# A change to a kernel

A Trainium2 kernel in Tile. Each change is traced through the code before it is run; then its result is given, and at the end why.

## The inputs

From the reference program:

~~~python
D_MODEL = 1024
BATCH = 1
SEQ = 512
DEPTH = 2
N_MIXERS = 2
N_S5_LAYERS = (DEPTH + 1) // 2
N_ATTN_LAYERS = DEPTH // 2
S5_GROUP = 16
S5_GROUPS = D_MODEL // S5_GROUP
S5_STATE = 64
S5_DT_MIN = 1e-3
S5_DT_MAX = 1e-1
S5_EIG_CLIP = -1e-4
ATTN_HEAD_DIM = 64
ATTN_HEADS = D_MODEL // (2 * ATTN_HEAD_DIM)
Q_BLOCK = 128
REL_BUCKETS = 32
REL_MAX_DIST = 128
D_FF = 2816
CONV_WIDTH = 3
NORM_EPS = 1e-6
SUBLN_EPS = 1e-5
kernel_name = "hybrid_s5_diffattn_convffn_encoder"
_drawn_inputs = setup_inputs
def setup_inputs(seed: int = 0) -> dict:
    key = jax.random.key(seed)
    ks = jax.random.split(key, 32)
    nA, nB = N_S5_LAYERS, N_ATTN_LAYERS
    G, P, C = S5_GROUPS, S5_STATE, S5_GROUP
    D, F, dh = D_MODEL, D_FF, ATTN_HEAD_DIM
    nrm = jax.random.normal
    f32 = jnp.float32
    lam_im_base = jnp.pi * jnp.arange(P, dtype=f32)
    return {
        "x": nrm(ks[0], (BATCH, SEQ, D), f32),
        "rel_bias": 0.5 * nrm(ks[1], (REL_BUCKETS, ATTN_HEADS), f32),
        "norm_mix_g": 1.0 + 0.02 * nrm(ks[2], (DEPTH, D), f32),
        "norm_ffn_g": 1.0 + 0.02 * nrm(ks[3], (DEPTH, D), f32),
        "final_norm_g": 1.0 + 0.02 * nrm(ks[4], (D,), f32),
        "s5_lambda_re": -0.5 + 0.01 * nrm(ks[5], (nA, 2, G, P), f32),
        "s5_lambda_im": lam_im_base + 0.01 * nrm(ks[6], (nA, 2, G, P), f32),
        "s5_log_step": jax.random.uniform(ks[7], (nA, 2, G), f32,
                                          minval=math.log(S5_DT_MIN), maxval=math.log(S5_DT_MAX)),
        "s5_b_re": nrm(ks[8], (nA, 2, G, P, C), f32) * (0.5 / C) ** 0.5,
        "s5_b_im": nrm(ks[9], (nA, 2, G, P, C), f32) * (0.5 / C) ** 0.5,
        "s5_c_re": nrm(ks[10], (nA, 2, G, C, P), f32) * (0.5 / P) ** 0.5,
        "s5_c_im": nrm(ks[11], (nA, 2, G, C, P), f32) * (0.5 / P) ** 0.5,
        "s5_d": nrm(ks[12], (nA, D), f32),
        "s5_glu_w": nrm(ks[13], (nA, D, D), f32) * D ** -0.5,
        "s5_glu_b": 0.01 * nrm(ks[14], (nA, D), f32),
        "attn_w_qkv": nrm(ks[15], (nB, D, 3 * D), f32) * D ** -0.5,
        "attn_lambda_q1": 0.1 * nrm(ks[16], (nB, dh), f32),
        "attn_lambda_k1": 0.1 * nrm(ks[17], (nB, dh), f32),
        "attn_lambda_q2": 0.1 * nrm(ks[18], (nB, dh), f32),
        "attn_lambda_k2": 0.1 * nrm(ks[19], (nB, dh), f32),
        "attn_subln_g": 1.0 + 0.02 * nrm(ks[20], (nB, 2 * dh), f32),
        "attn_w_o": nrm(ks[21], (nB, D, D), f32) * D ** -0.5,
        "ffn_w_up": nrm(ks[22], (DEPTH, D, 2 * F), f32) * D ** -0.5,
        "ffn_conv_w": nrm(ks[23], (DEPTH, CONV_WIDTH, 2 * F), f32) * CONV_WIDTH ** -0.5,
        "ffn_conv_b": 0.01 * nrm(ks[24], (DEPTH, 2 * F), f32),
        "ffn_w_down": nrm(ks[25], (DEPTH, F, D), f32) * F ** -0.5,
    }
def setup_inputs(seed=0):
    import zlib
    import numpy as np
    out = dict(_drawn_inputs(seed))
    spreads = {}
    factors = {'norm_ffn_g': 2.976,
     'final_norm_g': 24.284,
     's5_lambda_re': 200.0,
     's5_glu_b': 8.0,
     'attn_subln_g': 84.306,
     'ffn_conv_b': 4.931,
     's5_lambda_im': 24.32,
     's5_log_step': 25.515,
     's5_b_re': 33.728,
     's5_b_im': 33.56,
     's5_c_re': 33.704,
     's5_c_im': 33.4}
    for name, (base, spread) in spreads.items():
        noise = np.random.default_rng([zlib.crc32(name.encode()), seed]).standard_normal(out[name].shape)
        drawn = base * np.exp(spread * noise) if base else spread * noise
        out[name] = __import__('jax').numpy.asarray(drawn.astype(out[name].dtype))
    for name, factor in factors.items():
        out[name] = (out[name] * factor).astype(out[name].dtype)
    return out
~~~

## The kernel

This version passes the check below. Parts that the changes do not touch are left out, as marked.

~~~python
import math
from contextlib import ExitStack
import numpy as np
import concourse.bass as bass
import concourse.tile as tile
from concourse import mybir
from concourse._compat import with_exitstack
F32 = mybir.dt.float32
F32R = mybir.dt.float32r
I32 = mybir.dt.int32
AF = mybir.ActivationFunctionType
ALU = mybir.AluOpType
AX = mybir.AxisListType
PSUM = bass.MemoryType.PSUM
D = 1024
T = 512
NF = 22
# ... lines 18 to 27 left out
C_GLUB, C_MIX1, C_FFN0, C_FFN1, C_FIN, C_CW, C_CB, C_SUB = 0, 8, 16, 24, 32, 40, 304, 392
NVEC = 393
DBG = None
@with_exitstack
def trunk(ctx, tc, xs, xt, sp, bx, cx, sv, vec, lamv, biasw, wglu, wup, wdn, wv, wqk, wo, out):
    nc = tc.nc
    V, S, G, PE, SY = nc.vector, nc.scalar, nc.gpsimd, nc.tensor, nc.sync
    def pool(name, bufs, side=None, space=None):
        kw = dict(name=name, bufs=bufs, reuse_waits="tile")
        if side:
            kw["side"] = side
        if space:
            kw["space"] = space
        return tc.alloc_tile_pool(**kw)
    ctx.enter_context(tc.manual_schedule())
    const = pool("const", 1, "left")
    hup = pool("hup", 1, "left")
    ap_ = pool("arena", 4, "left")
    def arena(dt, shape, name):
        return ap_.tile(shape, dt, tag="A", name=name)
    u = hup.tile([128, 64, 64], F32, tag="hu", name="u")
    s5c = pool("s5c", 1, "left")
# ... lines 50 to 53 left out
    vect = const.tile([128, NVEC], F32, name="vect")
    izp = pool("iz", 1, "left")
    IZ = izp.tile([128, 64, 2, 2, 32], F32, name="IZ")
    syp = pool("syp", 4, "left")
# ... lines 58 to 62 left out
    bxt = arena(F32, [128, 2, 2048], "bxt")
    SY.dma_start(out=spt, in_=sp)
    SY.dma_start(out=svt, in_=sv)
    for i in range(4):
        SY.dma_start(out=u[:, 16 * i:16 * i + 16], in_=xs[:, 1024 * i:1024 * i + 1024])
    SY.dma_start(out=bxt, in_=bx)
    SY.dma_start(out=cxt, in_=cx)
    SY.dma_start(out=vect, in_=vec)
# ... lines 71 to 74 left out
    ident = svt[:, 224:352]
    ones = const.tile([128, 1], F32, name="ones")
    V.memset(ones, 1.0)
    units = [(wglu[i], 2048) for i in range(4)]
    def ffn_units(l):
        us = [(wup[l, j], 2048) for j in range(12)]
        us += [(wdn[l, m], 1408) for m in range(8)]
        us += [(wup[l, j], 2048) for j in range(12, 22)]
        us += [(wdn[l, 8 + m], 1408) for m in range(8)]
        return us
    units += ffn_units(0)
    units += [(wv[i], 1024) for i in range(8)]
    units += [(wqk[h // 2, h % 2], 1024) for h in range(16)]
    units += [(wo[i], 2048) for i in range(4)]
    units += ffn_units(1)
    class WStream:
        def __init__(self):
            self.raw, self.hl, self.nd, self.ns, self.cur = {}, {}, 0, 0, -1
        def dma(self):
            i = self.nd
            if i < len(units):
                src, n = units[i]
                r = self.rawp.tile([128, 2048], F32, tag="raw", name=f"raw{i}")
# ... lines 98 to 130 stand in the diff
        live = list(gens)
        while live:
            for g in list(live):
                try:
                    next(g)
                except StopIteration:
                    live.remove(g)
    ps1 = pool("ps1", 1, space=PSUM)
    sq = arena(F32, [128, 4096], "sq")
    tsc = arena(F32, [128, 4096], "tsc")
    uf = u.rearrange("p g j -> p (g j)")
    nxt = [0]
    def tmp(n=64):
        o = nxt[0]
        nxt[0] += n
        assert nxt[0] <= 4096
        return tsc[:, o:o + n]
    ssp = ps1.tile([128, 512], F32, tag="k", name="ssp", bufs=2)
    for i in range(4):
        S.activation(sq[:, 1024 * i:1024 * i + 1024], uf[:, 1024 * i:1024 * i + 1024], AF.Square)
    for i in range(8):
        PE.matmul(ssp, lhsT=bd, rhs=sq[:, 512 * i:512 * i + 512], start=(i == 0), stop=(i == 7))
    def gain(g0, g1):
        for gi in range(g0, g1):
            S.activation(u[:, gi], u[:, gi], AF.Copy, scale=gnu[:, gi:gi + 1])
    lre, lim, lst = spt[:, 0], spt[:, 1], spt[:, 2]
    def vexp(dst, z):
        n, r, p = tmp(), tmp(), tmp()
        V.tensor_scalar(z, z, -87.0, 88.0, op0=ALU.max, op1=ALU.min)
        yield
        V.tensor_scalar(n, z, LOG2E, MAGIC, op0=ALU.mult, op1=ALU.add)
        yield
        V.tensor_scalar(n, n, MAGIC, None, op0=ALU.subtract)
        yield
        V.scalar_tensor_tensor(r, n, -LN2_HI, z, op0=ALU.mult, op1=ALU.add)
        yield
        V.scalar_tensor_tensor(r, n, -LN2_LO, r, op0=ALU.mult, op1=ALU.add)
        yield
        V.tensor_scalar(p, r, EXP_C[7], None, op0=ALU.mult)
        yield
        for k in range(6, 0, -1):
            V.scalar_tensor_tensor(p, p, EXP_C[k], r, op0=ALU.add, op1=ALU.mult)
            yield
        V.tensor_scalar(r.bitcast(I32), n, 127.0, 8388608.0, op0=ALU.add, op1=ALU.mult)
        yield
        V.scalar_tensor_tensor(dst, p, 1.0, r, op0=ALU.add, op1=ALU.mult)
        yield
    step, mag, ang, nn, rr, sh, cs, sn, zz = (tmp() for _ in range(9))
    nr, den, q1, q2, q3, q4 = (tmp() for _ in range(6))
    def ch_den():
        V.tensor_scalar(lre, lre, -1e-4, None, op0=ALU.min)
        yield
        V.tensor_tensor(q1, lre, lre, op=ALU.mult)
        yield
        V.tensor_tensor(q2, lim, lim, op=ALU.mult)
        yield
        V.tensor_tensor(den, q1, q2, op=ALU.add)
# ... lines 188 to 190 left out
    def ch_ang():
        V.tensor_tensor(ang, step, lim, op=ALU.mult)
        yield
        V.tensor_scalar(nn, ang, 1.0 / (2 * math.pi), MAGIC, op0=ALU.mult, op1=ALU.add)
        yield
        V.tensor_scalar(nn, nn, MAGIC, None, op0=ALU.subtract)
        yield
        V.scalar_tensor_tensor(rr, nn, -TWO_PI_1, ang, op0=ALU.mult, op1=ALU.add)
        yield
        V.scalar_tensor_tensor(rr, nn, -TWO_PI_2, rr, op0=ALU.mult, op1=ALU.add)
        yield
        V.scalar_tensor_tensor(rr, nn, -TWO_PI_3, rr, op0=ALU.mult, op1=ALU.add)
        yield
        V.tensor_scalar(rr, rr, PI_CLAMP, -PI_CLAMP, op0=ALU.min, op1=ALU.max)
        S.activation(sh, rr, AF.Sin, scale=0.5)
        S.activation(sn, rr, AF.Sin)
# ... lines 207 to 210 left out
        V.tensor_tensor(cs, sh, sh, op=ALU.mult)
        yield
        V.tensor_scalar(cs, cs, -2.0, 1.0, op0=ALU.mult, op1=ALU.add)
        yield
    def ch_mag():
        V.tensor_tensor(zz, step, lre, op=ALU.mult)
# ... lines 217 to 223 left out
    FRh = tmp(512).rearrange("p (k d) -> p k d", d=64)
    FIh = tmp(512).rearrange("p (k d) -> p k d", d=64)
    V.tensor_tensor(PRh[:, 1], mag, cs, op=ALU.mult)
    V.tensor_tensor(PIh[:, 1], mag, sn, op=ALU.mult)
    mbuf = [tmp(256) for i in range(4)] + [tmp(64) for i in range(4)]
    def cmul(orr, oi, ar, ai, br, bi, n, alt=0):
# ... lines 230 to 232 left out
        V.tensor_tensor(v[0], ar, br, op=ALU.mult)
        yield
        V.tensor_tensor(v[1], ai, bi, op=ALU.mult)
        yield
        V.tensor_tensor(v[2], ar, bi, op=ALU.mult)
        yield
        V.tensor_tensor(v[3], ai, br, op=ALU.mult)
        yield
        V.tensor_tensor(orr, v[0], v[1], op=ALU.subtract)
        yield
        V.tensor_tensor(oi, v[2], v[3], op=ALU.add)
        yield
    def pk(k, n=1):
        if n == 1:
            return PRh[:, k], PIh[:, k]
        return [x[:, k:k + 1].to_broadcast([128, n, 64]) for x in (PRh, PIh)]
    def ch_f():
        V.tensor_scalar(nr, PRh[:, 1], -1.0, None, op0=ALU.add)
# ... lines 251 to 253 left out
        V.tensor_tensor(q1, nr, lre, op=ALU.mult)
# ... lines 255 to 257 left out
        V.tensor_tensor(q2, nr, lim, op=ALU.mult)
        yield
        V.tensor_tensor(q1, q1, q3, op=ALU.add)
        yield
        V.tensor_tensor(q4, q4, q2, op=ALU.subtract)
# ... lines 263 to 275 left out
    def ftab(g4):
        f = F[g4] = ps1.tile([128, 2, 2, 8, 16], F32, tag="F", name="F", bufs=2)
        for dr in range(2):
            for ti, tab in enumerate((FRh, FIh)):
                src = tab[64 * dr:64 * dr + 64, :, g4 * 16:g4 * 16 + 16]
                if dr == 0:
                    src = src[:, ::-1]
                for ri in range(2):
                    dst = f[64 * ri:64 * ri + 64, dr, ti]
                    sg = 1.0 if ri + ti == 0 else -1.0
                    if g4 == 0 and dr == 1:
                        V.tensor_scalar(dst, src, sg, None, op0=ALU.mult)
                    else:
                        S.mul(dst, src, sg)
# ... lines 290 to 293 left out
    def tok():
        ss, ms, rt = tmp(), tmp(), tmp()
        V.tensor_reduce(ss, ssp.rearrange("p (g j) -> p j g", j=64), axis=AX.X, op=ALU.add)
        V.tensor_scalar(ms, ss, 1.0 / D, 1e-6, op0=ALU.mult, op1=ALU.add)
        rsqrt(rst, ms, rt)
    def unorm(c):
        ub = u[:, 8 * c:8 * c + 8]
        G.tensor_tensor(ub, ub, rst.unsqueeze(1).to_broadcast([128, 8, 64]), op=ALU.mult)
    ddg = vs.tile([128, 16, 16], F32, name="ddg")
    G.tensor_tensor(
        ddg, dq.unsqueeze(2).to_broadcast([128, 16, 16]), dmask.unsqueeze(1).to_broadcast([128, 16, 16]), op=ALU.mult
# ... lines 305 to 309 left out
    def bc(x, d0):
        return x[:, d0:d0 + 8].unsqueeze(2).to_broadcast([128, 8, 8, 16])
    def kbc(tab):
        return tab.rearrange("p k d -> p d k").unsqueeze(3).to_broadcast([128, 8, 8, 16])
# ... lines 314 to 317 left out
    def wbuild():
        for b4 in range(4):
            wt = arena(F32, [128, 2, 16, 8, 16], f"W{b4}")
            W.append(wt)
            for hf in range(2):
                for dr in range(2):
                    d0 = dr * 64 + (2 * b4 + hf) * 8
                    dst = wt[:, dr, hf * 8:hf * 8 + 8]
# ... lines 326 to 361 left out
    for b in range(18):
        p2, dr = divmod(b, 2)
        if b < 16:
            d0 = dr * 64 + p2 * 8
            f = F[p2 // 2]
            fl = (p2 % 2) * 8
# ... lines 368 to 385 left out
        if b < 16:
# ... lines 387 to 399 left out
            if dr == 1:
                kq = vs.tile([128, 2, 2, 128], F32, tag="kq", name="kq", bufs=2)
                S.copy(kq, kps)
# ... lines 403 to 410 left out
            for _ in range(4):
                next(fgen, None)
        if b % 2 == 0 and b >= 2:
            kq = kqs[b // 2 - 1]
            V.tensor_tensor(kq[:, 0, :, 112:128], kq[:, 0, :, 112:128], kq[:, 1, :, 0:16], op=ALU.add)
            V.tensor_tensor(kq[:, 0, :, 112:128], kq[:, 0, :, 112:128], ddg[:, b - 2:b], op=ALU.add)
        if b % 2 == 1 and b >= 3:
            kt(b // 2 - 1, kqs.pop(b // 2 - 1))
        if b == 1:
            chains(cmul(*pk(3), *pk(1), *pk(2), 1), cmul(*pk(5), *pk(1), *pk(4), 1, alt=1))
            chains(cmul(PRh[:, 6:9], PIh[:, 6:9], PRh[:, 2:5], PIh[:, 2:5], *pk(4, 3), 3))
            for dr in range(2):
                for ri in range(2):
                    for tab, src in ((PR, PRh), (PI, PIh)):
                        G.tensor_scalar(tab[64 * ri:64 * ri + 64, :, 64 * dr:64 * dr + 64], src[64 * dr:64 * dr + 64, 1:9],
                                        -1.0 if tab is PI and ri == 0 else 1.0, None, op0=ALU.mult)
            for e in range(2):
                for dr in range(2):
                    rows = slice(64 * dr, 64 * dr + 64)
                    av, iv = (x[rows, 8].rearrange("p (r e) -> p r e", e=2)[:, :, e] for x in (PRh, PIh))
                    for c0, src, sg in ((32 * dr, av, 1.0), (64 + 64 * dr, iv, 1.0), (96 + 64 * dr, iv, -1.0)):
                        G.tensor_scalar(sct[64 * e:64 * e + 64, c0:c0 + 32], src, sg, None, op0=ALU.mult)
    for _ in wgen:
# ... lines 434 to 436 left out
    tp = pool("tp", 1, "left")
    TT = tp.tile([128, 8, 64, 16], F32, name="TT")
    for t in range(8):
        SY.dma_start(out=TT[0:16 * (t + 1), t], in_=KF[16 * (7 - t):128])
        if t < 7:
            SY.dma_start(out=TT[16 * (t + 1):128, t], in_=KB[16:16 * (8 - t)])
    ps2 = pool("ps2", 1, space=PSUM)
    yb = {}
    scp = ps2.tile([128, 512], F32, tag="scp", name="scp", bufs=1)
    S.copy(scp[:, 0:192], sct)
    ARt = scp[:, 0:64].rearrange("p (d r) -> p d r", d=2)
    AIt = scp[:, 64:192].rearrange("p (d i r) -> p d i r", d=2, i=2)
    acc = [ps2.tile([128, 2, 32], F32, tag=f"acc{i}", name=f"acc{i}", bufs=1) for i in range(2)]
    def intra(bk):
        yp = ps2.tile([128, 4, 8, 16], F32, tag="yp", name="yp", bufs=5)
        yb[bk] = yp
        for pl in range(4):
            for e in range(2):
                gi = (bk * 4 + pl) * 2 + e
                PE.matmul(yp[64 * e:64 * e + 64, pl], lhsT=u[:, gi], rhs=TT[:, :, gi], start=(pl == 0), stop=False,
                          skip_group_check=True)
    NB = 5
    ys = [s5c.tile([128, 4, 8, 16], F32, name=f"ys{i}") for i in range(8 - NB)]
    for bk in range(NB, 8):
        intra(bk)
        S.copy(ys[bk - NB], yb.pop(bk))
# ... lines 463 to 467 left out
    def out_half(bk, half, dr):
        yp = yb[bk]
        j0 = 32 * half
        for pl in range(4):
            pr = bk * 4 + pl
            for e in range(2):
                gl = (pr % 8) * 2 + e
                r0 = 64 * e + j0
                PE.matmul(yp[r0:r0 + 32, pl], lhsT=IZ[:, j0:j0 + 32, dr, e, pr], rhs=W[pr // 8][:, dr, gl],
                          start=False, stop=True, skip_group_check=True, tile_position=(0, r0))
    for s in range(64):
        sl = s % 8
        cur = St[:, sl]
        if s < 63:
            if sl == 7:
                Sn = syp.tile([128, 8, 2, 2, 32], F32, tag="yy", name="St")
                nx = Sn[:, 0]
            else:
                Sn = St
                nx = St[:, sl + 1]
            for dr in range(2):
                V.tensor_tensor(acc[dr], cur[:, dr], ARt[:, dr].unsqueeze(1).to_broadcast([128, 2, 32]), op=ALU.mult)
                V.tensor_tensor(scr0[:, dr], cur[:, dr, ::-1], AIt[:, dr], op=ALU.mult)
            for dr in range(2):
                V.tensor_tensor(acc[dr], acc[dr], scr0[:, dr], op=ALU.add)
            for dr in range(2):
                j = s if dr == 0 else 63 - s
                V.tensor_tensor(nx[:, dr], acc[dr], IZ[:, j, dr], op=ALU.add)
        if sl == 7:
            b8 = s - 7
            for dr in range(2):
                for e in range(2):
                    for ri in range(2):
                        src = St[64 * e:64 * e + 64, :, dr, ri]
                        if dr == 0:
                            dst = IZ[64 * ri:64 * ri + 64, b8:b8 + 8, dr, e]
                        else:
                            dst = IZ[64 * ri:64 * ri + 64, 56 - b8:64 - b8, dr, e]
                            src = src[:, ::-1]
                        S.copy(dst, src)
# ... lines 508 to 513 left out
    ws.rawp = pool("raw", 2, "right")
    ws.whl = pool("whl", 2, "right")
    ws.dma()
    ws.dma()
    gx = [None, None]
    def ghl(m):
        i = (m % 4) * 2 + m // 4
        t = gx[i // 4]
        return t[:, i % 4, 0], t[:, i % 4, 1]
    Yt = {}
    def out_fin(bk):
        if bk >= NB:
            yb[bk] = ps2.tile([128, 4, 8, 16], F32, tag="yp", name="yp", bufs=5)
            for pl in range(4):
                pr = bk * 4 + pl
                for dr in range(2):
                    for e in range(2):
                        PE.matmul(yb[bk][64 * e:64 * e + 64, pl], lhsT=IZ[:, :, dr, e, pr],
                                  rhs=W[pr // 8][:, dr, (pr % 8) * 2 + e], start=(pl + dr == 0), stop=True,
                                  skip_group_check=True)
# ... lines 534 to 538 left out
        Y = Yt[bk // 2]
        dst = Y[:, :, (bk % 2) * 4:(bk % 2) * 4 + 4]
        src = yb.pop(bk).rearrange("p r t c -> p t r c")
        if bk >= NB:
            V.tensor_tensor(dst, src, ys[bk - NB].rearrange("p r t c -> p t r c"), op=ALU.add)
        elif bk % 2 == 0:
            S.copy(dst, src)
        else:
            V.tensor_copy(dst, src)
    def gelu(blk):
        Y = Yt.pop(blk)
        if blk % 2 == 0:
            gx[blk // 2] = arena(F32R, [128, 4, 2, 512], f"gx{blk}")
        for e in range(2):
            tr = ps2.tile([128, 64, 8], F32, tag="yp", name="tr", bufs=5)
            for t in range(8):
                PE.transpose(tr[:, :, t], Y[64 * e:64 * e + 64, t].rearrange("p r c -> p (r c)"),
                             ident[64 * e:64 * e + 64, 64 * e:64 * e + 64])
            gt = syp.tile([128, 512], F32, tag="yy", name="gt")
            S.activation(gt, tr.rearrange("p j t -> p (j t)"), AF.Gelu_apprx_tanh)
            ghi, glo = ghl(e * 4 + blk)
            S.activation(ghi, gt, AF.Copy)
            V.tensor_tensor(glo, gt, ghi.bitcast(F32), op=ALU.subtract)
    for blk in range(4):
# ... lines 563 to 565 left out
            gelu(blk - 1)
        if blk == 1:
            ws.split(0)
            ws.split(1)
    gelu(3)
    h = hup.tile([128, 8, 512], F32, tag="hu", name="h")
    for i in range(2):
        SY.dma_start(out=h[:, 4 * i:4 * i + 4], in_=xt[:, 2048 * i:2048 * i + 2048].rearrange("p (m t) -> p m t", t=512))
    ps2.release()
    syp.release()
    izp.release()
    s5c.release()
    xnp = pool("xnp", 1, "left")
    wk = pool("wk", 1, "left")
    xhi = xnp.tile([128, 8, 512], F32R, name="xhi")
    xlo = xnp.tile([128, 8, 512], F32R, name="xlo")
    psd = [None]
    def mm3(ps, wh, wl, xh, xl, first, last):
        PE.matmul(ps, lhsT=wh, rhs=xh, start=first, stop=False)
# ... lines 585 to 616 stand in the diff
    gl = pool("glu", 1, "left")
    lamt = gl.tile([128, 4, 64], F32, name="lamt")
    S.dma_start(out=lamt, in_=lamv)
    lt = gl.tile([128, 2, 64], F32, name="lt")
    lsum = gl.tile([128, 4], F32, name="lsum")
    for i in range(2):
        V.tensor_tensor(lt[:, i], lamt[:, 2 * i], lamt[:, 2 * i + 1], op=ALU.mult)
        V.tensor_reduce(lsum[:, i:i + 1], lt[:, i], axis=AX.X, op=ALU.add)
    S.activation(lsum[:, 2:4], lsum[:, 0:2], AF.Exp)
    nlam = const.tile([128, 1], F32, name="nlam")
    V.tensor_tensor(nlam, lsum[:, 3:4], lsum[:, 2:3], op=ALU.subtract)
    V.tensor_scalar(nlam, nlam, -LAMBDA_INIT, None, op0=ALU.add)
    gsub = const.tile([128, 1], F32, name="gsub")
    V.tensor_scalar(gsub, vect[:, C_SUB:C_SUB + 1], 1.0 - LAMBDA_INIT, None, op0=ALU.mult)
# ... lines 631 to 641 stand in the diff
                o = (ml * 8 + k) * 128
# ... lines 643 to 658 stand in the diff
            G.memset(t[:, 0:514:513], 0.0)
# ... lines 660 to 734 stand in the diff
            ws.split(1)
            for kl in range(2):
                k = un * 2 + kl
                for q in range(4):
                    xh, xl = xhi[:, k, 128 * q:128 * q + 128], xlo[:, k, 128 * q:128 * q + 128]
                    wk_h, wk_l = wh[:, kl * 512:kl * 512 + 512], wl[:, kl * 512:kl * 512 + 512]
                    PE.matmul(vps[q], lhsT=xh, rhs=wk_h, start=(k == 0), stop=False)
                    PE.matmul(vps[q], lhsT=xh, rhs=wk_l, start=False, stop=False)
                    PE.matmul(vps[q], lhsT=xl, rhs=wk_h, start=False, stop=(k == 7))
            if eh == 0 and un == 1:
                rtok = rstd_stat(ssum[0], D, 1e-6)
                rtk = const.tile([128, 4], F32, name="rtk")
                V.tensor_copy(rtk, rtok)
            if eh == 0 and un == 2:
                rbt = rstd_bcast(rtk, D)
        for q in range(4):
            hi, lo = vsl[eh][:, q, 0], vsl[eh][:, q, 1]
# ... lines 752 to 778 stand in the diff
    wop = {}
    def owt(hf, m):
# ... lines 781 to 787 stand in the diff
    def osum(hf, m, ps, ks):
        wh, wl = owt(hf, m)
        for k in ks:
            o = ((m % 4) * 4 + k) * 128
            mm3(ps, wh[:, o:o + 128], wl[:, o:o + 128], ot[hf][:, k, 0], ot[hf][:, k, 1], k == 0, k == 3)
    def oadd(hf, m, ps, first=False):
        V.tensor_tensor(h[:, m], ps, h[:, m], op=ALU.add)
        if hf == 1:
            norm_part(m, C_FFN1, first)
    def ofull(hf, m):
        def f():
            ps = bank("pj", "po")
            osum(hf, m, ps, range(4))
            oadd(hf, m, ps)
        return f
    sc, mxs, pds, biases = {}, {}, {}, {}
    def load_bias(hd):
        biases[hd] = at.tile([128, 896], F32, tag="bias", name="bias", bufs=2)
        SY.dma_start(out=biases[hd], in_=biasw[hd])
    def scores(i):
        hd, q = divmod(i, 4)
        t = qk[hd]
        mx = mxs[i] = at.tile([128, 8], F32, tag="mx", name="mx", bufs=4)
        pss = [bank("sc", "sc") for _ in range(2)]
        for n, (a, b) in enumerate(((0, 2), (0, 3), (1, 2))):
            for c in range(2):
                r = slice(64 * c, 64 * c + 64)
                PE.matmul(pss[c], lhsT=t[r, a, 128 * q:128 * q + 128], rhs=t[r, b], start=(n == 0), stop=(n == 2))
        sc[i] = []
        for c in range(2):
            s = at.tile([128, 512], F32, tag=f"s{c}", name="s", bufs=3 - c)
            V.tensor_tensor_reduce(s, pss[c], biases[hd][:, 384 - 128 * q:896 - 128 * q], op0=ALU.add, op1=ALU.max,
# ... lines 820 to 832 stand in the diff
        pds[i] = s0
    ptt = arena(F32R, [128, 4, 2, 512], "pt")
    def transp(i):
        pd = pds.pop(i)
        q = i % 4
        ps = bank("tr", "ptp").rearrange("p (k t) -> p k t", t=128)
        for kt in range(4):
            PE.transpose(ps[:, kt], pd[:, 128 * kt:128 * kt + 128], ident)
        hi, lo = ptt[:, :, 0, 128 * q:128 * q + 128], ptt[:, :, 1, 128 * q:128 * q + 128]
        S.activation(hi, ps, AF.Copy)
        return lambda: V.tensor_tensor(lo, ps, hi.bitcast(F32), op=ALU.subtract)
    pvs = {}
    def pv(hd):
        ps = bank("pv", "pvp")
        for kt in range(4):
# ... lines 848 to 872 stand in the diff
    fill += [ofull(0, m) for m in range(8)]
    fill = fill[::-1]
    def fl(n=1):
# ... lines 876 to 948 stand in the diff
    xnp.release()
    ws.whl.release()
    ws.rawp.release()
    ap_.release()
    hup.release()
    const.release()
def _buckets():
    rel = np.arange(-511, 512)
    n = np.abs(rel)
    nf = np.maximum(n, 1).astype(np.float32)
    large = 8 + (np.log(nf / np.float32(8)) / np.float32(math.log(128 / 8)) * np.float32(8)).astype(np.int32)
    large = np.minimum(large, 15)
    return np.where(rel > 0, 16, 0) + np.where(n < 8, n, large)
def _layout(i):
    f = np.ascontiguousarray
    a = {k: np.asarray(v) for k, v in i.items()}
    x = a["x"][0]
    r = {}
# ... lines 967 to 998 left out
    vec[:, C_MIX1:C_MIX1 + 8] = cols(a["norm_mix_g"][1])
    vec[:, C_FFN0:C_FFN0 + 8] = cols(a["norm_ffn_g"][0])
    vec[:, C_FFN1:C_FFN1 + 8] = cols(a["norm_ffn_g"][1])
    vec[:, C_FIN:C_FIN + 8] = cols(a["final_norm_g"])
    vec[:, C_CW:C_CW + 264] = cols(a["ffn_conv_w"])
    vec[:, C_CB:C_CB + 88] = cols(a["ffn_conv_b"])
# ... lines 1005 to 1013 left out
    w = a["ffn_w_up"].reshape(2, 8, 128, 2, NF, 128)
    r["wup"] = f(w.transpose(0, 4, 2, 3, 1, 5).reshape(2, NF, 128, 2048))
# ... lines 1016 to 1026 left out
def kernel(**inputs):
# ... lines 1028 to 1037 left out
    return np.ascontiguousarray(y.reshape(128, 8, 512).transpose(2, 1, 0).reshape(1, T, D))
~~~

## The check

Each version is built for the chip and then run in the instruction-level simulator with its race detector on. The run must end, and the outputs must be finite and agree with the reference within bounds. A version can fail by a data race, a semaphore race, a deadlock, NaN or inf, wrong values, a read of memory that it has not written, or a refusal by the build. The simulator fills memory that was never written with NaN and refuses most reads of bytes that still belong to an earlier tile. Tile gives a tile its slot at its first write; tiles of one tag take their slots in the order in which the code first writes them, while other ready work may be reordered; a deadlock over slots is found when the kernel is built. The race detector takes semaphore waits and drains, with what follows from them, as order. Queue order serves between TensorE's matmuls and transposes, except in the row-tile case below; on another engine it does not order a compute instruction's write after an earlier compute instruction's read, whatever the distance. It also counts as data races, when nothing orders them, two engines on one PSUM bank and 32-partition quadrant, reads included; two matmuls from different row tiles of one tiling mode into one bank and quadrant; and two Pool instructions in which different Q7 cores both read or both write the same 16 partitions, the cores being counted from each operand's start partition. A wait on an engine's compute instruction covers its earlier compute instructions. Most reads of SBUF or PSUM bytes last written under another tensor's name are refused, padding included.

## Change 1, to the kernel above

~~~diff
--- before.py
+++ after.py
@@ -98,33 +98,40 @@
                 SY.dma_start(out=r[:, 0:n], in_=src)
                 self.raw[i] = r
                 self.nd += 1
-        def split(self, half):
+        def split(self, half, parts="hl"):
             i = self.ns
             if i >= len(units):
                 return
             n = units[i][1]
-            if half == 0:
+            if half == 0 and "h" in parts:
                 self.hl[i] = (
                     self.whl.tile([128, 2048], F32R, tag="hi", name=f"hi{i}"),
                     self.whl.tile([128, 2048], F32R, tag="lo", name=f"lo{i}"),
                 )
             h0, h1 = (0, n // 256 * 128) if half == 0 else (n // 256 * 128, n)
             hi, lo = self.hl[i]
-            S.activation(hi[:, h0:h1], self.raw[i][:, h0:h1], AF.Copy)
-            V.tensor_tensor(lo[:, h0:h1], self.raw[i][:, h0:h1], hi[:, h0:h1].bitcast(F32), op=ALU.subtract)
-            if half == 1:
-                del self.raw[i]
-                self.ns += 1
+            if "h" in parts:
+                S.activation(hi[:, h0:h1], self.raw[i][:, h0:h1], AF.Copy)
+            if "l" in parts:
+                V.tensor_tensor(lo[:, h0:h1], self.raw[i][:, h0:h1], hi[:, h0:h1].bitcast(F32), op=ALU.subtract)
+                if half == 1:
+                    del self.raw[i]
+                    self.ns += 1
         def start(self):
             self.cur += 1
             while self.nd < min(self.cur + 3, len(units)):
                 self.dma()
             return self.hl.pop(self.cur)
     ws = WStream()
-    def rsqrt(dst, src, tmp, iters=3):
+    def rsqrt(dst, src, tmp, iters=3, V=V):
         V.tensor_scalar(dst.bitcast(I32), src.bitcast(I32), -0.5, 1597463007.0, op0=ALU.mult, op1=ALU.add)
         for _ in range(iters):
             V.tensor_tensor(tmp, dst, dst, op=ALU.mult)
+            if V is G:
+                V.tensor_tensor(tmp, tmp, src, op=ALU.mult)
+                V.tensor_scalar(tmp, tmp, -0.5, 1.5, op0=ALU.mult, op1=ALU.add)
+                V.tensor_tensor(dst, dst, tmp, op=ALU.mult)
+                continue
             V.scalar_tensor_tensor(tmp, tmp, -0.5, src, op0=ALU.mult, op1=ALU.mult)
             V.scalar_tensor_tensor(dst, tmp, 1.5, dst, op0=ALU.add, op1=ALU.mult)
     def chains(*gens):
@@ -585,32 +592,42 @@
         PE.matmul(ps, lhsT=wh, rhs=xl, start=False, stop=False)
         PE.matmul(ps, lhsT=wl, rhs=xh, start=False, stop=last)
     ssum = [None]
+    pend = []
+    def settle():
+        for f in pend:
+            f()
+        pend.clear()
     def norm_part(m, gcol, first, split=True):
-        sqt = wk.tile([128, 512], F32, tag="sqt", name="sqt", bufs=1)
+        settle()
+        if split:
+            gc = vect[:, gcol + m:gcol + m + 1]
+            S.activation(xhi[:, m], h[:, m], AF.Copy, scale=gc)
+            pend.append(lambda: V.scalar_tensor_tensor(
+                xlo[:, m], h[:, m], gc, xhi[:, m].bitcast(F32), op0=ALU.mult, op1=ALU.subtract))
+        sqt = wk.tile([128, 512], F32, tag="sqt", name="sqt", bufs=2)
         S.activation(sqt, h[:, m], AF.Square)
         if first:
             ssum[0] = wk.tile([128, 512], F32, tag="ssum", name="ssum", bufs=1)
             G.tensor_copy(ssum[0], sqt)
         else:
             G.tensor_tensor(ssum[0], ssum[0], sqt, op=ALU.add)
-        if split:
-            gc = vect[:, gcol + m:gcol + m + 1]
-            S.activation(xhi[:, m], h[:, m], AF.Copy, scale=gc)
-            V.scalar_tensor_tensor(xlo[:, m], h[:, m], gc, xhi[:, m].bitcast(F32), op0=ALU.mult, op1=ALU.subtract)
-    def rstd_stat(src, n, eps):
+    def rstd_stat(src, n, eps, V=V):
         st = psd[0].tile([128, 512], F32, tag="aux", name="st", bufs=1)
         for q in range(4):
             PE.matmul(st[:, q:q + 1], lhsT=src[:, 128 * q:128 * q + 128], rhs=ones, start=True, stop=True)
         t3 = wk.tile([128, 3, 4], F32, tag="t3", name="t3", bufs=2)
-        V.tensor_scalar(t3[:, 0], st[:, 0:4], 1.0 / n, eps, op0=ALU.mult, op1=ALU.add)
-        rsqrt(t3[:, 1], t3[:, 0], t3[:, 2])
+        if V is G:
+            S.activation(t3[:, 0], st[:, 0:4], AF.Copy, bias=eps, scale=1.0 / n)
+        else:
+            V.tensor_scalar(t3[:, 0], st[:, 0:4], 1.0 / n, eps, op0=ALU.mult, op1=ALU.add)
+        rsqrt(t3[:, 1], t3[:, 0], t3[:, 2], V=V)
         return t3[:, 1]
     def rstd_bcast(rt, n):
         rp = psd[0].tile([128, 512], F32, tag="aux", name="rp", bufs=1)
         for q in range(4):
             PE.matmul(rp[:, 128 * q:128 * q + 128], lhsT=rt[:, q:q + 1].to_broadcast([128, 128]), rhs=ident,
                       start=True, stop=True)
-        rb = wk.tile([128, 512], F32, tag=f"rb{n}", name="rb", bufs=1)
+        rb = wk.tile([128, 512], F32, tag="rb" if n == D else "ssum", name="rb", bufs=1)
         S.copy(rb, rp)
         return rb
     psd[0] = pool("ps3", 1, space=PSUM)
@@ -631,11 +648,19 @@
     hb = gl.tile([128, 8], F32, name="hb")
     V.tensor_scalar(hb, vect[:, C_GLUB:C_GLUB + 8], 0.5, None, op0=ALU.mult)
     korder = [0, 4, 1, 5, 2, 6, 3, 7]
+    gsum = []
+    def gate_sum(m):
+        gsum.append(gl.tile([128, 512], F32, tag="gs", name="gs", bufs=2))
+        G.tensor_tensor(gsum[-1], *(x.bitcast(F32) for x in ghl(m)), op=ALU.add)
+    gate_sum(0)
     for un in range(4):
         wh, wl = ws.start()
         for ml in range(2):
             m = 2 * un + ml
-            ws.split(ml)
+            ws.split(ml, "h")
+            gs = gsum.pop()
+            if m < 7:
+                gate_sum(m + 1)
             ps = psd[0].tile([128, 512], F32, tag="mm", name="ps", bufs=6)
             for ki, k in enumerate(korder):
                 ghi, glo = ghl(k)
@@ -643,16 +668,16 @@
                 mm3(ps, wh[:, o:o + 128], wl[:, o:o + 128], ghi, glo, ki == 0, ki == 7)
             th = gl.tile([128, 512], F32, tag="th", name="th", bufs=2)
             S.activation(th, ps, AF.Tanh, bias=hb[:, m:m + 1], scale=0.5)
-            ghi, glo = ghl(m)
-            gs = gl.tile([128, 512], F32, tag="gs", name="gs", bufs=2)
-            G.tensor_tensor(gs, ghi.bitcast(F32), glo.bitcast(F32), op=ALU.add)
+            ws.split(ml, "l")
             V.scalar_tensor_tensor(th, th, 1.0, gs, op0=ALU.add, op1=ALU.mult)
             V.scalar_tensor_tensor(h[:, m], th, 0.5, h[:, m], op0=ALU.mult, op1=ALU.add)
             norm_part(m, C_FFN0, m == 0)
     if DBG:
         SY.dma_start(out=DBG["h1"], in_=h.rearrange("p m t -> p (m t)"))
     gl.release()
-    def ffn(l, next_gcol, split_next, hook):
+    settle()
+    fst = []
+    def ffn(l, next_gcol):
         fp = pool(f"ffn{l}", 1, "left")
         tpb = [fp.tile([128, 514], F32, name=f"tpb{i}") for i in range(4)]
         for t in tpb:
@@ -660,75 +685,112 @@
         _, rb = None, None
         acts = {}
         state = {"rb": None, "slot": None, "nt": 0}
+        later = []
+        def evac(j, gv, ps):
+            tb = tpb[state["nt"] % 4]
+            state["nt"] += 1
+            c = gv * NF + j
+            cw = [vect[:, C_CW + (l * 3 + i) * 44 + c:C_CW + (l * 3 + i) * 44 + c + 1] for i in range(3)]
+            cb = vect[:, C_CB + l * 44 + c:C_CB + l * 44 + c + 1]
+            V.tensor_tensor(tb[:, 1:513], ps, state["rb"], op=ALU.mult)
+            acc = fp.tile([128, 512], F32, tag="acc", name="acc", bufs=4)
+            S.activation(acc, tb[:, 1:513], AF.Identity, bias=cb, scale=cw[1])
+            flush()
+            later.append(lambda: conv(j, gv, tb, cw, acc))
+        def conv(j, gv, tb, cw, acc):
+            V.scalar_tensor_tensor(acc, tb[:, 0:512], cw[0], acc, op0=ALU.mult, op1=ALU.add)
+            V.scalar_tensor_tensor(acc, tb[:, 2:514], cw[2], acc, op0=ALU.mult, op1=ALU.add)
+            if gv == 0:
+                S.activation(acc, acc, AF.Silu)
+                state["gate"] = acc
+                return
+            a0 = state["gate"]
+            if j % 4 == 0:
+                state["slot"] = arena(F32R, [128, 4, 2, 512], f"act{l}_{j}")
+            hi, lo = (state["slot"][:, j % 4, i] for i in range(2))
+            V.tensor_tensor(a0, a0, acc, op=ALU.mult)
+            S.activation(hi, a0, AF.Copy)
+            later.append(lambda: V.tensor_tensor(lo, a0, hi.bitcast(F32), op=ALU.subtract))
+            acts[j] = (hi, lo)
+        def flush():
+            todo = later[:]
+            later.clear()
+            for f in todo:
+                f()
+        def upmm(w, gv, k, ps):
+            o = (gv * 8 + k) * 128
+            mm3(ps, w[0][:, o:o + 128], w[1][:, o:o + 128], xhi[:, k], xlo[:, k], k == 0, k == 7)
         def up(j):
-            wh, wl = ws.start()
-            accs = []
-            def evac(gv, ps):
-                tb = tpb[state["nt"] % 4]
-                state["nt"] += 1
-                c = gv * NF + j
-                cw = [vect[:, C_CW + (l * 3 + i) * 44 + c:C_CW + (l * 3 + i) * 44 + c + 1] for i in range(3)]
-                cb = vect[:, C_CB + l * 44 + c:C_CB + l * 44 + c + 1]
-                V.tensor_tensor(tb[:, 1:513], ps, state["rb"], op=ALU.mult)
-                acc = fp.tile([128, 512], F32, tag="acc", name="acc", bufs=4)
-                S.activation(acc, tb[:, 1:513], AF.Identity, bias=cb, scale=cw[1])
-                V.scalar_tensor_tensor(acc, tb[:, 0:512], cw[0], acc, op0=ALU.mult, op1=ALU.add)
-                V.scalar_tensor_tensor(acc, tb[:, 2:514], cw[2], acc, op0=ALU.mult, op1=ALU.add)
-                accs.append(acc)
+            w = ws.start()
+            if j == 0:
+                ws.split(0)
+                pss = [psd[0].tile([128, 512], F32, tag="mm", name="ps", bufs=6) for _ in range(2)]
+                for k in range(8):
+                    for gv in range(2):
+                        upmm(w, gv, k, pss[gv])
+                ws.split(1)
+                state["first"] = pss, rstd_stat(ssum[0], D, 1e-6)
+                return
             for gv in range(2):
-                ws.split(gv)
+                ws.split(gv, "h")
                 ps = psd[0].tile([128, 512], F32, tag="mm", name="ps", bufs=6)
                 for k in range(8):
-                    o = (gv * 8 + k) * 128
-                    mm3(ps, wh[:, o:o + 128], wl[:, o:o + 128], xhi[:, k], xlo[:, k], k == 0, k == 7)
-                    if j == 0 and gv == 1 and k == 0:
-                        rt = rstd_stat(ssum[0], D, 1e-6)
-                    if j == 0 and gv == 1 and k == 6:
+                    upmm(w, gv, k, ps)
+                    if j == 1 and gv == 0 and k == 5:
+                        ws.split(0, "l")
+                        pss, rt = state["first"]
                         state["rb"] = rstd_bcast(rt, D)
-                if j == 0 and gv == 0:
-                    ps0 = ps
-                    continue
-                if j == 0:
-                    evac(0, ps0)
-                evac(gv, ps)
-            if j % 4 == 0:
-                state["slot"] = arena(F32R, [128, 4, 2, 512], f"act{l}_{j}")
-            sl = state["slot"]
-            S.activation(accs[0], accs[0], AF.Silu)
-            V.tensor_tensor(accs[0], accs[0], accs[1], op=ALU.mult)
-            S.activation(sl[:, j % 4, 0], accs[0], AF.Copy)
-            V.tensor_tensor(sl[:, j % 4, 1], accs[0], sl[:, j % 4, 0].bitcast(F32), op=ALU.subtract)
-            acts[j] = (sl[:, j % 4, 0], sl[:, j % 4, 1])
+                        evac(0, 0, pss[0])
+                        evac(0, 1, pss[1])
+                evac(j, gv, ps)
+                if j > 1 or gv == 1:
+                    ws.split(gv, "l")
         def down(hf):
+            flush()
             for m in range(8):
                 wh, wl = ws.start()
+                if m == 0:
+                    flush()
                 ws.split(0)
                 ws.split(1)
                 ps = psd[0].tile([128, 512], F32, tag="mm", name="ps", bufs=6)
                 for k in range(11):
                     ah, al = acts[hf * 11 + k]
                     mm3(ps, wh[:, k * 128:k * 128 + 128], wl[:, k * 128:k * 128 + 128], ah, al, k == 0, k == 10)
+                    if hf == 1 and l == 1 and m == 7 and k == 8:
+                        st = psd[0].tile([128, 512], F32, tag="aux", name="st", bufs=1)
+                        for q in range(4):
+                            PE.matmul(st[:, q:q + 1], lhsT=ssum[0][:, 128 * q:128 * q + 128], rhs=ones, start=(q == 0),
+                                      stop=False, skip_group_check=True)
                 V.tensor_tensor(h[:, m], ps, h[:, m], op=ALU.add)
-                if hf == 1:
-                    norm_part(m, next_gcol, m == 0, split_next)
+                if hf == 1 and l == 0:
+                    norm_part(m, next_gcol, m == 0)
+                elif hf == 1 and m < 7:
+                    norm_part(m, next_gcol, m == 0, False)
+                    S.activation(hg[m], h[:, m], AF.Copy, scale=vect[:, next_gcol + m:next_gcol + m + 1])
+                elif hf == 1:
+                    sq7 = wk.tile([128, 512], F32, tag="sqt", name="sqt", bufs=2)
+                    S.activation(sq7, h[:, m], AF.Square)
+                    fst[:] = st, sq7
         for j in range(12):
             up(j)
         down(0)
         for j in range(12, 22):
             up(j)
         down(1)
+        settle()
         fp.release()
-    ffn(0, C_MIX1, True, None)
+    ffn(0, C_MIX1)
     psd[0].release()
     if DBG:
         SY.dma_start(out=DBG["h2"], in_=h.rearrange("p m t -> p (m t)"))
     at = pool("attn", 1, "left")
     psd[0] = pool("ps4", 1, space=PSUM)
     def bank(tag, name):
-        return psd[0].tile([128, 512], F32, tag=tag, name=name, bufs={"sc": 2, "tr": 2, "pj": 2, "pv": 1, "aux": 1}[tag])
+        return psd[0].tile([128, 512], F32, tag=tag, name=name, bufs={"sc": 3, "tr": 1, "pj": 2, "pv": 1, "aux": 1}[tag])
     vsl = [arena(F32R, [128, 4, 2, 512], f"v{i}") for i in range(2)]
     for eh in range(2):
-        vps = [bank(t, "vps") for t in (("sc", "sc", "tr", "tr"), ("pj", "pj", "pv", "sc"))[eh]]
+        vps = [bank(t, "vps") for t in (("sc", "sc", "sc", "tr"), ("pj", "pj", "pv", "sc"))[eh]]
         for un in range(4):
             wh, wl = ws.start()
             ws.split(0)
@@ -752,27 +814,36 @@
             S.activation(hi, vps[q], AF.Copy, scale=rtk[:, q:q + 1])
             V.scalar_tensor_tensor(lo, vps[q], rtk[:, q:q + 1], hi.bitcast(F32), op0=ALU.mult, op1=ALU.subtract)
     qk = {}
+    post = []
+    hold = []
+    def flush():
+        for f in post:
+            f()
+        post[:] = hold
+        hold.clear()
     def proj(hd, which):
         st = {}
+        def evac(ps):
+            if which == 0:
+                qk[hd] = at.tile([128, 4, 512], F32R, tag="qk", name="qkt", bufs=2)
+            tq = at.tile([128, 512], F32, tag="tq", name="tq", bufs=1)
+            V.scalar_tensor_tensor(tq, ps, 0.125 if which == 0 else 1.0, rbt, op0=ALU.mult, op1=ALU.mult)
+            t = qk[hd]
+            S.activation(t[:, 2 * which], tq, AF.Copy)
+            V.tensor_tensor(t[:, 2 * which + 1], tq, t[:, 2 * which].bitcast(F32), op=ALU.subtract)
         def part(k0):
             def f():
                 if k0 == 0:
                     st["w"] = ws.start()
                     st["ps"] = bank("pj", "pj")
-                    if which == 0:
-                        qk[hd] = at.tile([128, 4, 512], F32R, tag="qk", name="qkt", bufs=2)
-                if k0 < 4:
-                    ws.split(k0 // 2)
+                if k0 % 4 == 0:
+                    ws.split(k0 // 4)
                 wh, wl = st["w"]
                 for k in range(k0, k0 + 2):
                     mm3(st["ps"], wh[:, k * 128:k * 128 + 128], wl[:, k * 128:k * 128 + 128], xhi[:, k], xlo[:, k],
                         k == 0, k == 7)
                 if k0 == 6:
-                    tq = at.tile([128, 512], F32, tag="tq", name="tq", bufs=1)
-                    V.scalar_tensor_tensor(tq, st["ps"], 0.125 if which == 0 else 1.0, rbt, op0=ALU.mult, op1=ALU.mult)
-                    t = qk[hd]
-                    S.activation(t[:, 2 * which], tq, AF.Copy)
-                    V.tensor_tensor(t[:, 2 * which + 1], tq, t[:, 2 * which].bitcast(F32), op=ALU.subtract)
+                    (hold if which == 0 and hd > 1 else post).append(lambda: evac(st["ps"]))
             return f
         return [part(k0) for k0 in (0, 2, 4, 6)]
     ot = {}
@@ -781,7 +852,7 @@
         un = 2 * hf + m // 4
         if un not in wop:
             wop[un] = ws.start()
-            if un < 3:
+            if un < 2:
                 ws.split(0)
                 ws.split(1)
         return wop[un]
@@ -820,13 +891,15 @@
                                    scale=1.0, scalar=-3.0e38, accum_out=mx[:, c:c + 1])
             sc[i].append(s)
         V.tensor_scalar(mx[:, 2:4], mx[:, 0:2], -1.0, None, op0=ALU.mult)
+    def expo(i):
+        mx = mxs[i]
         for c in range(2):
             S.activation(sc[i][c], sc[i][c], AF.Exp, bias=mx[:, 2 + c:3 + c], accum_out=mx[:, 4 + c:5 + c])
     def norm1(i):
         mx = mxs[i]
         V.reciprocal(mx[:, 6:8], mx[:, 4:6])
         V.tensor_tensor(mx[:, 7:8], mx[:, 7:8], nlam, op=ALU.mult)
-        G.tensor_scalar(sc[i][1], sc[i][1], mx[:, 7:8], None, op0=ALU.mult)
+        S.activation(sc[i][1], sc[i][1], AF.Copy, scale=mx[:, 7:8])
     def norm2(i):
         s0, s1 = sc.pop(i)
         V.scalar_tensor_tensor(s0, s0, mxs.pop(i)[:, 6:7], s1, op0=ALU.mult, op1=ALU.add)
@@ -848,25 +921,30 @@
             c0 = 128 * (hd % 4)
             vh, vl = (vsl[hd // 4][:, kt, i, c0:c0 + 128] for i in range(2))
             mm3(ps, vh, vl, ptt[:, kt, 0], ptt[:, kt, 1], kt == 0, kt == 3)
-        sqt = wk.tile([128, 512], F32, tag="sqt", name="sqt", bufs=1)
+        sqt = wk.tile([128, 512], F32, tag="sqt", name="sqt", bufs=2)
         S.activation(sqt, ps, AF.Square)
         pvs[hd] = (ps, sqt)
-    def sub1(hd):
-        pvs[hd] += (rstd_stat(pvs[hd][1], 128, 1e-5),)
+    def sub1(hd, eng=G):
+        pvs[hd] += (rstd_stat(pvs[hd][1], 128, 1e-5, eng),)
     def sub2(hd):
         ps, _, rt = pvs.pop(hd)
         rb = rstd_bcast(rt, 128)
+        pvs[hd] = (ps, rb)
+    def sub3(hd):
+        ps, rb = pvs.pop(hd)
         tq = at.tile([128, 512], F32, tag="tq", name="tq", bufs=1)
         V.scalar_tensor_tensor(tq, ps, gsub, rb, op0=ALU.mult, op1=ALU.mult)
         if hd % 4 == 0:
             ot[hd // 4] = arena(F32R, [128, 4, 2, 512], f"o{hd}")
         o = ot[hd // 4]
         S.activation(o[:, hd % 4, 0], tq, AF.Copy)
-        V.tensor_tensor(o[:, hd % 4, 1], tq, o[:, hd % 4, 0].bitcast(F32), op=ALU.subtract)
+        post.append(lambda: V.tensor_tensor(o[:, hd % 4, 1], tq, o[:, hd % 4, 0].bitcast(F32), op=ALU.subtract))
     load_bias(0)
     load_bias(1)
     for f in proj(0, 0) + proj(0, 1):
         f()
+        flush()
+    flush()
     fill = []
     for hd in range(1, 8):
         fill += proj(hd, 0) + proj(hd, 1)
@@ -876,73 +954,98 @@
         for _ in range(n):
             if fill:
                 fill.pop()()
-    fl(2)
+    fl(4)
     for i in range(32):
         hd, q = divmod(i, 4)
         if q == 0 and 0 < hd < 7:
             load_bias(hd + 1)
-        scores(i)
-        if i >= 6 and i % 4 == 2:
-            pv((i - 6) // 4)
-        lo = transp(i - 2) if i >= 2 else None
+        if i >= 9 and q == 1:
+            sub3((i - 9) // 4)
         if i >= 1:
             norm1(i - 1)
+        scores(i)
+        late = i >= 6 and i % 4 == 2
+        lo = transp(i - 2) if i >= 2 and not late else None
+        if late:
+            pv((i - 6) // 4)
+        expo(i)
         if lo:
             lo()
-        fl()
         if i >= 1:
             norm2(i - 1)
-        if i >= 6 and i % 4 == 3:
-            sub1((i - 7) // 4)
+        if late:
+            transp(i - 2)()
+        flush()
+        if i < 26:
+            fl()
+        if i >= 8 and q == 0:
+            sub2((i - 8) // 4)
         fl()
-        if i >= 8 and i % 4 == 0:
-            sub2((i - 8) // 4)
+        if late:
+            sub1((i - 6) // 4)
     sub2(6)
+    norm1(31)
+    pp = {}
+    def part(m, tag):
+        pp[m] = bank(tag, "po")
+        osum(1, m, pp[m], range(3))
+    fl()
     lo = transp(30)
-    norm1(31)
     lo()
     norm2(31)
-    fl(8)
-    pp = {}
-    for m in range(2):
-        pp[m] = bank("sc", "po")
-        osum(1, m, pp[m], range(3))
-    lo = transp(31)
-    lo()
-    for m in range(2, 4):
-        pp[m] = bank("pj", "po")
-        osum(1, m, pp[m], range(3))
+    sub3(6)
+    flush()
+    fl()
+    part(0, "sc")
+    transp(31)()
+    ws.split(0)
+    ws.split(1)
+    part(1, "sc")
     pv(7)
-    m = 4
-    pp[m] = bank("tr", "po")
-    osum(1, m, pp[m], range(3))
-    sub1(7)
-    m = 5
-    pp[m] = bank("tr", "po")
-    osum(1, m, pp[m], range(3))
+    part(2, "sc")
+    sub1(7, V)
+    part(3, "tr")
     sub2(7)
+    part(4, "pj")
+    sub3(7)
+    flush()
     for n, m in enumerate(range(8)):
         if m not in pp:
-            pp[m] = bank("pj", "po")
-            osum(1, m, pp[m], range(3))
+            part(m, ("pj", "pv", "sc")[m - 5])
         osum(1, m, pp[m], [3])
         oadd(1, m, pp[m], n == 0)
-        if m in (3, 4):
-            ws.split(m - 3)
+        if m in (3, 5):
+            ws.split(m // 4)
+    settle()
     if DBG:
         SY.dma_start(out=DBG["h3"], in_=h.rearrange("p m t -> p (m t)"))
     at.release()
     psd[0].release()
     psd[0] = pool("ps5", 1, space=PSUM)
-    ffn(1, C_FIN, False, None)
+    fin = pool("fin", 1, "left")
+    hg = [fin.tile([128, 512], F32, name=f"hg{m}") for m in range(8)]
+    ffn(1, C_FIN)
     if DBG:
         SY.dma_start(out=DBG["h4"], in_=h.rearrange("p m t -> p (m t)"))
-    fin = pool("fin", 1, "left")
-    rb = rstd_bcast(rstd_stat(ssum[0], D, 1e-6), D)
-    for m in range(8):
-        y = fin.tile([128, 512], F32, tag="y", name="y", bufs=4)
-        V.scalar_tensor_tensor(y, h[:, m], vect[:, C_FIN + m:C_FIN + m + 1], rb, op0=ALU.mult, op1=ALU.mult)
-        (SY if m % 2 == 0 else S).dma_start(out=out[:, 512 * m:512 * m + 512], in_=y)
+    st, sq7 = fst
+    for q in range(4):
+        PE.matmul(st[:, q:q + 1], lhsT=sq7[:, 128 * q:128 * q + 128], rhs=ones, start=False, stop=True,
+                  skip_group_check=True)
+    t3 = wk.tile([128, 3, 4], F32, tag="t3", name="t3", bufs=2)
+    V.tensor_scalar(t3[:, 0], st[:, 0:4], 1.0 / D, 1e-6, op0=ALU.mult, op1=ALU.add)
+    rsqrt(t3[:, 1], t3[:, 0], t3[:, 2])
+    rp = psd[0].tile([128, 512], F32, tag="aux", name="rp", bufs=1)
+    for q in range(4):
+        PE.matmul(rp[:, 128 * q:128 * q + 128], lhsT=t3[:, 1, q:q + 1].to_broadcast([128, 128]), rhs=ident,
+                  start=True, stop=True)
+    rb = wk.tile([128, 512], F32, tag="rb", name="rb", bufs=1)
+    S.copy(rb, rp)
+    for m, eng in ((0, V), (5, G), (1, V), (2, V), (6, G), (3, V), (4, V), (7, V)):
+        if m == 7:
+            V.scalar_tensor_tensor(hg[m], h[:, m], vect[:, C_FIN + m:C_FIN + m + 1], rp, op0=ALU.mult, op1=ALU.mult)
+        else:
+            eng.tensor_tensor(hg[m], hg[m], rp if eng is V else rb, op=ALU.mult)
+        (SY if m in (0, 2, 4, 6) else S).dma_start(out=out[:, 512 * m:512 * m + 512], in_=hg[m])
     psd[0].release()
     fin.release()
     wk.release()
~~~

### Trace

1. The diff, in order.
 - `split` gains `parts`, so the ScalarE "h" half and the VectorE "l" half can be issued apart.
 - `rsqrt` and `rstd_stat` gain an engine argument, with a Pool branch.
 - `norm_part` defers the `xlo` write through `pend`/`settle`; `sqt` gets 2 bufs; the 128-wide `rb` moves to tag "ssum".
 - GLU: `gate_sum` runs one m ahead on tag "gs".
 - `ffn`: `evac`/`conv`/`flush`; `up(0)` interleaves two PSUM banks; `down` accumulates `st` in "aux".
 - Attention banks become sc 3, tr 1, pj 2, pv 1, aux 1.
 - `proj` evacuates through `post`/`hold`; `sub3` splits off `sub2`; the loop and tail are reordered.
 - Output: `hg` tiles in an earlier `fin` pool, with multiplies on V and G.

2. Weight stream. Is `ns` stepped once per unit? Only the "l" part of half 1 runs `self.ns += 1`. For j=2: `split(0,"h")`, `split(0,"l")`, `split(1,"h")`, `split(1,"l")`. For j=1, gv=0, the "l" comes at k==5, and `if j > 1 or gv == 1` prevents a second. `raw{c+2}` reuses the slot of `raw{c}`, whose four reads are issued before `start()` for c. In the tail, `part(0)` starts wo2, the explicit splits do wo3, and `part(4)` starts wo3. The splits at m=3 (0) and m=5 (5//4=1) do the first unit of ffn 1, after wo2's last reader. Closed.

3. Pool `rsqrt`. Operands are `t3` slices in SBUF, [128,4], and `st` in PSUM is read by `S.activation`, so Pool touches no PSUM. Each op keeps the same partitions, so no Q7 core crosses into another's 16. Legal.

4. `norm_part`. Each call settles the previous m, and `settle()` follows GLU, ffn and the output projection, so `xlo` is written before its matmuls. Each lambda has its own `m` and `gc`. Closed.

5. Tag "ssum". `ssum[0]` of ffn 0 is last read at eh=0, un=1. The 128-wide `rb` of `sub2(hd)` is read in `sub3(hd)` before the next one. The new `ssum` is written in `oadd(1,0)`, after `sub3(7)`. Closed.

6. ffn ring "acc", 4 bufs. A0 = evac(j,0), A1 = evac(j,1), A2 = evac(j+1,0), A3 = evac(j+1,1). `conv(j,1)` runs inside evac(j+1,0) and queues the lo of A0, which runs in the flush of evac(j+1,1). A4 needs a free slot at evac(j+2,0), after that. `down` flushes twice before its matmuls, so `acts[21]` is complete.

7. `st` in `down`, l=1, m=7, k=8: q=0 has `start`, q=1..3 do not. By the Trainium skill's PSUM page the first clears the bank's bits, so later columns overwrite and the final `sq7` matmuls accumulate. `ssum[0]` then holds m=0..6. Nothing else uses "aux" between. Correct.

8. Banks: 3+1+2+1+1 = 8. `pv` is taken at i=4hd+6 and freed by `sub3` at 4hd+9, before 4hd+10. `tr`: the lo of each transpose is issued before the next transpose. `fin` (16 KiB) plus ffn (about 16.1 KiB) stands where `at` needed about 35 KiB. Closed.

9. Fill count: 7·8 + 8 = 64 parts. Issued: 4 + 26 + 32 + 2 = 64. The count after iteration i is 2i+6 for i ≤ 25.

10. `tq`, `bufs=1`, is shared by `evac` and `sub3`. Can a new `tq` be written while an old one still has a reader to come? Running by hand:
 - fl(4): proj(1,0). i=0,1: proj(1,1). i=2,3: proj(2,0), its evac into `hold`. i=4,5: proj(2,1), while evac(2,0) runs in the flush of i=5. i=6: flush runs evac(2,1). i=6,7: proj(3,0), its evac into `hold` at the second `fl` of i=7.
 - i=8: flush runs an empty `post`, then `post[:] = hold` gives [evac(3,0)].
 - i=9: `if i >= 9 and q == 1` calls `sub3(0)`. It writes `tq` on V, reads it on S into `o[:, 0, 0]`, and does `post.append(lambda: V.tensor_tensor(o[:, hd % 4, 1], tq, ...))`. Now `post` = [evac(3,0), lo(0)].
 - flush at i=9 runs evac(3,0) first: a new `tq` on the same one-buffer tag, first written by `V.scalar_tensor_tensor(tq, ps, ...)`. Only afterwards is lo(0) issued, which reads the old `tq`.

11. Does some line separate them? The old `tq` is released only after all its accessors, and lo(0) is one. The new tile's first write on V needs the slot, so it waits for lo(0). lo(0) is issued behind it on the same V queue. `ctx.enter_context(tc.manual_schedule())` is in force, which points to the written order being kept. VectorE is strict FIFO by the Trainium skill's TensorE page, so the write would wait for an instruction behind it. The only escape would be lo(0) being moved ahead as ready work; its inputs are ready, so that turns on how far the manual schedule binds.

12. Is it a single coincidence? The evac of proj(hd,0) lands at i=4hd-3 for hd ≥ 3: 9, 13, 17, 21, 25. `sub3` runs at those same iterations, always appended after the carried evac. Every such flush has the same order. In the old code `tq` was written and fully read before the next was made, in both places.

13. Output tail: `hg[5]` and `hg[6]` on G use `rb` in SBUF; V uses `rp` in PSUM with one PSUM input; m=7 reads `h` directly. S and V reads of `rp` are kept apart by Tile's bank tracking. Nothing found.

14. Weighing: data flow, counts, banks and operand rules hold. The one serious finding is the `tq` slot at i=9, where the new tile's first write precedes the old tile's last read on one queue, with one buffer. In written order that is a cycle over a slot, which the build would find. The forecast is a deadlock, with the remaining doubt being reordering of lo(0).

Verdict before the run: it deadlocks (chance of passing: 32 in 100).

### Result

The version deadlocked.

~~~text
DeadlockException: Deadlock detected!
Tile raw60_5965 (needed by I-5966, InstDMACopy from kernel.py::98) is waiting for a slot of tag 'raw' of pool 'raw' (bufs=2); all of that tag's slots are held by raw58_5733, raw59_5842.
Tile tq_5900 (needed by I-5901, InstTensorScalarPtr from kernel.py::830) is waiting for a slot of tag 'tq' (without tag= or offset=, a tile's tag is its name) of pool 'attn' (bufs=1); all of that tag's slots are held by tq_5868.
Tile pj_5967 (needed by I-5972, InstMatmult from kernel.py::591) is waiting for a slot of tag 'pj' (without tag= or offset=, a tile's tag is its name) of pool 'ps4' (bufs=2); all of that tag's slots are held by pj_5735, pj_5844.
If the tiles on a line above must be live at the same time, raise bufs= for their tag or give some of them another tag.
  line 1137, in kernel: with tile.TileContext(nc) as tc:
~~~

## Trying a fix

Steps 10 and 11 found it: tq_5900, needed by the evac write I-5901, waits for tq_5868, `sub3(0)`'s tile; raw60 and pj stall behind. A repair must issue `sub3`'s low-part read before any carried `evac`; putting it first in `post` covers every collision and keeps one buffer.

~~~diff
--- before.py
+++ after.py
@@ -939,5 +939,5 @@
         o = ot[hd // 4]
         S.activation(o[:, hd % 4, 0], tq, AF.Copy)
-        post.append(lambda: V.tensor_tensor(o[:, hd % 4, 1], tq, o[:, hd % 4, 0].bitcast(F32), op=ALU.subtract))
+        post.insert(0, lambda: V.tensor_tensor(o[:, hd % 4, 1], tq, o[:, hd % 4, 0].bitcast(F32), op=ALU.subtract))
     load_bias(0)
     load_bias(1)
~~~

At i=9, 13, 17, 21 and 25 `flush` now issues the old `tq`'s last read before `evac` writes the new one, so the slot wait points backwards. No tile or byte is added, and `pj` still frees before i=10. The main risk is a second fault in the output projection, ffn 1 or the output tail, which the build may not have reached, or a race that only the run can show; a recount of their slots found none. Chance of passing: 77 in 100.

The patched version passed the check.

The run confirms that `post.insert(0, ...)` cures the deadlock and that the check finds no second fault behind it; the patched version was not run on a chip. The patch moves one read ahead of the carried `evac` and adds no tile. It gives up only the order in which a carried `evac` went before `sub3`'s low-part subtraction, and no part of the change. The try's "must" is too strong: as the message itself offers, a second buffer for `tq`, or a tag of its own for `sub3`'s tile, would also remove this wait if SBUF has the room; neither was run.

## Why change 1 failed

A one-buffer tag gives its slot to a new tile only after the old tile's last reader, so that reader must not stand behind the new tile's first write on an engine whose order is kept; here both are VectorE instructions. The rule comes from `bufs=1` on `tq` and from `tc.manual_schedule()`. Before the change, `tq` was written and fully read in place, before the next one was made.

On a chip. The build stops while the instructions are being ordered, so no program exists and nothing reaches a chip.

The trace in hindsight. The forecast was right, by the cause the message prints. Steps 10 and 11 decided it. Recounted, step 9's 2i+6 parts and 64 in all hold, and so do step 12's iterations 9, 13, 17, 21 and 25. The doubt left open in steps 11 and 14, whether lo(0) might be moved ahead as ready work, is settled for this build: it was not. The trace named no second fault, and the patched version passes with the rest of the change in place.

To carry over. When a change defers the last reader of a one-buffer tile into a queue of closures, list what that queue already holds at that moment: if an earlier entry first writes the same tag on the deferred reader's engine, the slot is never freed while that engine's order is kept.
